# A change to a kernel

A Trainium2 kernel in raw Bass for eight cores. Each change is traced through the code before it is run; then its result is given, and at the end why.

## The inputs

From the reference program:

~~~python
D_MODEL = 2048
BATCH = 32
SEQ = 256
DEPTH = 2
DEC_BATCH = 2
DEC_SEQ = 1024
GRID_W = 64
D_MIX = D_MODEL
D_A = D_MIX // 2
D_B = D_MIX // 4
D_C = D_MIX - D_A - D_B
LRU_BLOCKS = 8
LRU_BW = D_A // LRU_BLOCKS
LRU_C = 8.0
CONV_A_W = 4
FNET_GROUPS = 4
FNET_GW = D_B // FNET_GROUPS
CONV_C_W = 31
D_IN = 2 * D_A + D_B + 2 * D_C
D_FF = ((8 * D_MODEL + 3 * 256 - 1) // (3 * 256)) * 256
N_MOD = 6
EPS = 1e-6
def setup_inputs(seed: int = 0) -> dict:
    key = jax.random.key(seed)
    ks = jax.random.split(key, 32)
    f32 = jnp.float32
    def nrm(k, shape, scale):
        return jax.random.normal(k, shape, f32) * scale
    a0 = jax.random.uniform(ks[12], (DEPTH, 2, D_A), f32, minval=0.9, maxval=0.999)
    return {
        "x_prompt": nrm(ks[0], (BATCH, SEQ, D_MODEL), 1.0),
        "x_sample": nrm(ks[1], (DEC_BATCH, DEC_SEQ, D_MODEL), 1.0),
        "c": nrm(ks[2], (DEC_BATCH, D_MODEL), 1.0),
        "state_lru": nrm(ks[3], (DEC_BATCH, DEPTH, 2, D_A), 1.0),
        "c_ctx": nrm(ks[4], (D_MODEL,), 1.0),
        "w_mod": nrm(ks[5], (DEPTH, D_MODEL, N_MOD * D_MODEL), 0.5 * D_MODEL ** -0.5),
        "b_mod": nrm(ks[6], (DEPTH, N_MOD * D_MODEL), 0.02),
        "norm_mix": 1.0 + nrm(ks[7], (DEPTH, D_MODEL), 0.02),
        "norm_ffn": 1.0 + nrm(ks[8], (DEPTH, D_MODEL), 0.02),
        "w_in": nrm(ks[9], (DEPTH, D_MODEL, D_IN), D_MODEL ** -0.5),
        "conv_a_w": nrm(ks[10], (DEPTH, CONV_A_W, D_A), CONV_A_W ** -0.5),
        "conv_a_b": nrm(ks[11], (DEPTH, D_A), 0.02),
        "lru_wa": nrm(ks[13], (DEPTH, 2, LRU_BLOCKS, LRU_BW, LRU_BW), LRU_BW ** -0.5),
        "lru_ba": nrm(ks[14], (DEPTH, 2, D_A), 0.02),
        "lru_wx": nrm(ks[15], (DEPTH, 2, LRU_BLOCKS, LRU_BW, LRU_BW), LRU_BW ** -0.5),
        "lru_bx": nrm(ks[16], (DEPTH, 2, D_A), 0.02),
        "lru_lam": jnp.log(a0) - jnp.log1p(-a0),
        "conv_c_w": nrm(ks[17], (DEPTH, CONV_C_W, D_C), CONV_C_W ** -0.5),
        "conv_c_b": nrm(ks[18], (DEPTH, D_C), 0.02),
        "ln_c_g": 1.0 + nrm(ks[19], (DEPTH, D_C), 0.02),
        "ln_c_b": nrm(ks[20], (DEPTH, D_C), 0.02),
        "out_norm": 1.0 + nrm(ks[21], (DEPTH, D_MIX), 0.02),
        "w_out": nrm(ks[22], (DEPTH, D_MIX, D_MODEL), D_MIX ** -0.5),
        "w_gu": nrm(ks[23], (DEPTH, D_MODEL, 2 * D_FF), D_MODEL ** -0.5),
        "w_down": nrm(ks[24], (DEPTH, D_FF, D_MODEL), D_FF ** -0.5),
        "final_norm": 1.0 + nrm(ks[25], (D_MODEL,), 0.02),
    }
~~~

## The kernel

This version passes the check below. Parts that the changes do not touch are left out, as marked.

~~~python
import math
from contextlib import ExitStack
import numpy as np
import concourse.bass as bass
import concourse.mybir as mybir
from concourse.bass_utils import run_bass_kernel_spmd
F32 = mybir.dt.float32
BF16 = mybir.dt.bfloat16
AF = mybir.ActivationFunctionType
ALU = mybir.AluOpType
D = 2048
NT = 1280
SEG = 256
NSEG = 5
L = 2
D_A, D_B, D_C = 1024, 512, 512
# ... lines 17 to 20 left out
CH = [(0, 512), (512, 512), (1024, 256)]
CHSEG = [(0, 2), (2, 2), (4, 1)]
CJ = [0, 0, 1]
BLK = 4096
XW, MW = 21790, 10240
FTO = [0, 1, 2, 3, 4, 5, 6, 7, 8, 9, 13, 14, 15, 10, 11, 12]
# ... lines 27 to 36 left out
NPV = _o
# ... lines 38 to 113 left out
def ffn_of(b):
    if b[0] == "mod":
        return 0 if b[1] or b[2] >= 40 else None
    return b[1] if b[0] in ("gu", "down", "down5") else None
class Sig:
    def __init__(self, sem, counts):
        self.sem, self.counts, self.n = sem, counts, 0
    def inc(self, *key, by=1):
        self.n += by
        self.counts[key] = self.n
        return self.sem, by
# ... lines 125 to 138 stand in the diff
class Signals:
    def __init__(self, nc, es, counts):
        self.of = {n: Sig(es.enter_context(nc.semaphore("s_" + n)), counts.setdefault(n, {})) for n in SIGNALS}
    def __getitem__(self, n):
        return self.of[n]
def build_once(counts):
# ... lines 145 to 148 left out
    main = {b: i for i, b in enumerate(b for b in blocks if b[0] != "P")}
    nmain = len(main)
    dr = {}
    dr["xT"] = nc.dram_tensor("xT", [128, 16, NT], F32, kind="ExternalInput").ap()
    dr["post"] = nc.dram_tensor("post", [128, 640], F32, kind="ExternalInput").ap()
    dr["cv"] = nc.dram_tensor("cv", [128, 32], F32, kind="ExternalInput").ap()
    dr["h0"] = nc.dram_tensor("h0", [128, L * 2 * 8 * NSEG], F32, kind="ExternalInput").ap()
    dr["mask"] = nc.dram_tensor("mask", [128, 4], F32, kind="ExternalInput").ap()
# ... lines 157 to 162 stand in the diff
    dr["st"] = nc.dram_tensor("st", [128, L * 2 * 8 * NSEG], F32, kind="ExternalOutput").ap()
    dr["xs"] = nc.dram_tensor("xs", [128, 16, NT], F32).ap()
    with ExitStack() as es:
        def sb(name, shape, dt):
            return es.enter_context(nc.sbuf_tensor("sb_" + name, shape, dt))
        xr = sb("x", [128, XW], F32)
        hbr = sb("hb", [128, 10240], F32)
        mr = sb("m", [128, MW], F32)
        wr = sb("wr", [128, 3, BLK], BF16)
        pv = sb("pv", [128, NPV], F32)
        modv = sb("modv", [128, L, 96, 2], F32)
        Amod = sb("Amod", [128, L, 2, 16, 2], F32)
# ... lines 175 to 179 left out
        stout = sb("stout", [128, L * 2 * 8 * NSEG], F32)
        maskt = sb("maskt", [128, 4], F32)
        cst = sb("cst", [128, 4], F32)
        ones = sb("ones", [128, 128], BF16)
        dsm = sb("dsm", [128, 1280], BF16)
# ... lines 185 to 190 stand in the diff
        def f32(reg, off, *shape):
            ap = reg[:, off:off + int(np.prod(shape))]
            return ap.rearrange("p (a b) -> p a b", a=shape[0], b=shape[1]) if len(shape) == 2 else ap
        def b16(reg, off, *shape):
            n = int(np.prod(shape))
# ... lines 196 to 202 left out
        post = f32(xr, 21150, 640)
        hb = b16(hbr, 0, 16, NT)
# ... lines 205 to 216 left out
        sq2 = b16(xr, 5120, 2, NT)
        vcs = [f32(xr, 13455, NT), f32(xr, 14735, NT), f32(hbr, 2560, NT), f32(hbr, 3840, NT)]
        T1 = f32(xr, 18590, NT)
        var, mean = f32(hbr, 0, NT), f32(hbr, 1280, NT)
        vpads = [b16(mr, 7680, NSEG, 286), b16(mr, 8395, NSEG, 286)]
        mA, mB, mC = b16(mr, 0, 8, NT), b16(mr, 5120, 4, NT), b16(mr, 7680, 4, NT)
# ... lines 223 to 230 stand in the diff
            return pv[:, PV_OFF[(name, l)]:PV_OFF[(name, l)] + n]
        def modc(l, i, kt, j):
            return modv[:, l, i * 16 + kt, j:j + 1]
# ... lines 234 to 262 left out
        bank_of = {}
        @block.sync
        def _(sp):
# ... lines 266 to 270 left out
            sp.dma_start(out=h0t[:], in_=dr["h0"]).then_inc(*S["h0"].inc(by=16))
            sp.dma_start(out=maskt[:], in_=dr["mask"]).then_inc(*S["mk"].inc(by=16))
            for l in range(L):
                src = dr["xT"] if l == 0 else dr["xs"]
                sp.wait_ge(*S["mA"].at(l, 7))
                if l:
                    sp.wait_ge(*S["xst"].at(15, 2))
                for kt in (0, 1, 2, 3, 5, 6, 7, 8, 9):
                    sp.dma_start(out=x[:, kt, :], in_=src[:, kt, :]).then_inc(*S["xin%d" % kt].inc(1 + l, by=16))
                sp.wait_ge(*S["cs"].at(("A", l), 7, 2))
                sp.dma_start(out=x[:, 4, :], in_=src[:, 4, :]).then_inc(*S["xin4"].inc(1 + l, by=16))
                sp.wait_ge(*S["glu"].at(l, 3, 2))
                for kt in (13, 14, 15):
                    sp.dma_start(out=x[:, kt, :], in_=src[:, kt, :]).then_inc(*S["xin%d" % kt].inc(1 + l, by=16))
                sp.wait_ge(*S["mC"].at(l, 1))
                for kt in (10, 11, 12):
                    sp.dma_start(out=x[:, kt, :], in_=src[:, kt, :]).then_inc(*S["xin%d" % kt].inc(1 + l, by=16))
                for c, (t0, W) in enumerate(CH):
                    for kt in range(16):
# ... lines 290 to 293 left out
                        else:
                            sp.wait_ge(*S["fin"].at(kt, c))
                            sp.dma_start(out=dr["yT"][:, kt, t0:t0 + W],
                                         in_=x[:, kt, t0:t0 + W]).then_inc(*S["yout"].inc(kt, c, by=16))
            sp.wait_ge(*S["st"].at(L - 1, 7, 1))
            sp.dma_start(out=dr["st"], in_=stout[:]).then_inc(*S["yout"].inc("st", by=16))
            sp.wait_ge(*S["yout"].at("st"))
# ... lines 301 to 306 stand in the diff
                    l, n = b[1], b[2]
                    if l or n >= 2:
                        pn = 8 * l + n - 2
                        pool.wait_ge(*S["gate"].at(pn // 8, pn % 8, 5, 1))
                    pool.dma_start(out=lruwb[:, n % 2, :],
                                   in_=dr["lruw"][l * 8 + n]).then_inc(*S["lw%d" % (n % 2)].inc(l, n, by=16))
# ... lines 313 to 319 left out
                src = dr["pstr"][b[2]] if b[0] == "P" else dr["ws"][main[b]]
                pool.dma_start(out=wblk(b, n // 128 if n % 512 else 8),
                               in_=src[:, 0:n].rearrange("p (a b) -> p a b", a=n // 128 if n % 512 else 8,
# ... lines 323 to 329 stand in the diff
                ring_at[ring] = i + 1
                bk = RINGS[ring][i % len(RINGS[ring])]
                if owner[bk] is not None:
                    pe.wait_ge(*owner[bk])
                owner[bk] = release
                bank_of[key] = bk
                return bk
            def group(bank, W, pairs, col=0):
                out = ps[:, bank, col:col + W]
                for i, (lt, rh) in enumerate(pairs):
                    ins = pe.matmul(out, lt, rh, start=(i == 0), stop=(i == len(pairs) - 1))
# ... lines 341 to 343 left out
            def mods(l, *at):
                for ml, b in mods_after(l, at):
# ... lines 346 to 353 left out
                    if (ml, b) == (1, 0):
                        pe.wait_ge(*S["modv"].at(0, 3, 1))
                    for tl in range(2):
# ... lines 357 to 380 stand in the diff
                pe.wait_ge(*landed(b))
                for c, (t0, W) in enumerate(CH):
                    if n == 0:
                        pe.wait_ge(*S["hb"].at(l, 0, c, 15))
                    bk = take("main", ("xa", l, n, c), S["xpad"].at(l, n, c))
                    dense(bk, W, t0, bv, 0, hb, 16).then_inc(*S["xa"].inc(l, n, c))
# ... lines 387 to 406 left out
                            bk = take("main", ("y", l, tile, s), S["ycp"].at(l, tile, s))
# ... lines 408 to 414 left out
                    bk = take("main", ("inb", l, tile, c), S["xbt"].at(l, tile, c))
# ... lines 416 to 424 left out
                    bk = take("main", ("p1", l, h, tile), S["mB"].at(l, h, tile))
# ... lines 426 to 467 left out
            def conv_c(l, j):
# ... lines 469 to 471 left out
                pe.wait_ge(*S["vph"].at(l, j, 1))
                for c, (t0, W) in enumerate(CH):
                    g0, ng = CHSEG[c]
                    bk = take("four", ("cc", l, j, c), S["vc"].at(l, j, c))
                    group(bk, W, [(bv[:, t, :], vpads[j % 2][:, g0:g0 + ng, t:t + 256])
# ... lines 477 to 482 stand in the diff
                mods(l, "C", 0)
                conv_c(l, 0)
                in_c(l, 2)
                mods(l, "C", 1)
                conv_c(l, 1)
                in_c(l, 3)
                mods(l, "C", 2)
# ... lines 490 to 507 stand in the diff
                    t0, W = CH[c]
                    b = ("out1", l, q)
                    bv = wblk(b, 12)
                    if i == 0:
                        pe.wait_ge(*S["msc"].at(l, "B", 3))
                        pe.wait_ge(*S["msc"].at(l, "A", 7))
                    if i % 6 == 0:
                        pe.wait_ge(*landed(b))
                    bk = take("four", ("op", l, i), S["xup"].at(l, "out1", i))
                    col = fl * 128
# ... lines 518 to 529 stand in the diff
                bvs = [wblk((kind, l, r), 4) for r in range(2)]
                if kind == "outC":
                    pe.wait_ge(*S["msc"].at(l, "C", 3))
                for c, (t0, W) in enumerate(CH):
                    for ft in range(16):
                        if c == 0 and ft % 8 == 0:
                            pe.wait_ge(*landed((kind, l, ft // 8)))
                        if kind == "down5" and ft == 0:
                            pe.wait_ge(*S["actb"].at(l, NHT - 1, c))
                        bk = take("four", ("tp", l, kind, c, ft), S["xup"].at(l, kind, c, ft))
                        dense(bk, W, t0, bvs[ft // 8], 128 * (ft % 8), rhs, 4).then_inc(*S["tp"].inc(l, kind, c, ft))
# ... lines 541 to 548 stand in the diff
                    for tl in range(nk):
                        t = q * 8 + tl
# ... lines 551 to 563 left out
                    for i in range(48):
# ... lines 565 to 571 left out
                        bk = take("seven", ("dn", l, q, i), S["xup"].at(l, ("F", q), i))
                        dense(bk, W, t0, wblk(b, 8), 128 * fl, actb, nk).then_inc(*S["dn"].inc(l, q, i))
            pe.wait_ge(*S["init"].at())
# ... lines 575 to 580 stand in the diff
                stage_ab(l)
                stage_c(l)
                stage_out(l)
                tail_pass(l, "outC", mC, ("nf", l))
# ... lines 585 to 587 left out
        def _(act):
            def square(tag, i, c, k, src):
                W = CH[c][1]
                act.activation(out=sqb[:, k % 2, 0:W], in_=src, func=AF.Square, scale=1.0).then_inc(*S["sq"].inc(tag, i, c))
            def norm_square(tag, c, i):
                t0, W = CH[c]
                if c or i >= 2:
                    pk = 16 * c + i - 2
# ... lines 596 to 612 stand in the diff
                               scale=-1.0).then_inc(*S["lrup"].inc(l, 0))
                act.wait_ge(*S["lrup"].at(l, 0))
                act.activation(out=lrup[:, l, 2, :], in_=lrup[:, l, 2, :], func=AF.Ln, scale=1.0,
                               bias=cst[:, 1:2]).then_inc(*S["lrup"].inc(l, 1))
# ... lines 617 to 689 left out
            def glu_gate(l, j, c):
# ... lines 691 to 694 left out
                act.activation(out=T1[:, t0:t0 + W], in_=ps[:, bank_of[("incv", l, j, c, 1)], 0:W], func=AF.Tanh,
                               scale=0.5).then_inc(*S["tg"].inc(l, j, c))
            def conv_out(l, j, c):
                t0, W = CH[c]
                act.wait_ge(*S["cc"].at(l, j, c))
                act.activation(out=vcs[j][:, t0:t0 + W], in_=ps[:, bank_of[("cc", l, j, c)], 0:W], func=AF.Identity,
                               scale=0.5, bias=pvc("ccb", l, j)).then_inc(*S["vc"].inc(l, j, c))
# ... lines 702 to 710 stand in the diff
                               scale=1.0).then_inc(*S["sq"].inc(tag, i))
            def stage_c(l):
# ... lines 713 to 720 left out
                group_square(l, "B", 0)
                group_square(l, "B", 1)
                glu_gate(l, 2, 0)
                group_square(l, "B", 2)
# ... lines 725 to 777 stand in the diff
                        act.wait_ge(*S["xup"].at(l, kind, c, i))
                        norm_square(tag, c, i)
                    root(tag, c, 16)
                    if c and to is not None:
# ... lines 782 to 810 left out
            for l in range(L):
                stage_ab(l)
                stage_c(l)
                stage_out(l)
                tail_pass(l, "outC", ("nf", l), (l, 1))
                ffn(l)
# ... lines 817 to 826 stand in the diff
                dve.wait_ge(*S["mod"].at(l, {0: 31, 2: 63, 1: 79, 3: 95}[part] if l == 0 else 95))
                for j in range(2):
                    dve.tensor_tensor(out=modv[:, l, f0:f1, j], in0=pm[:, f0:f1, j],
                                      in1=pv[:, PV_OFF[("bmod", l)] + f0:PV_OFF[("bmod", l)] + f1],
# ... lines 831 to 847 left out
            def add_pos(kt, at):
# ... lines 849 to 851 left out
                else:
                    tb = post[:, 128 + (kt - 8) * 64:192 + (kt - 8) * 64].unsqueeze(1).to_broadcast([128, 16, 64])
                dve.wait_ge(*S["xin%d" % kt].at(at))
                dve.tensor_tensor(out=xv, in0=xv, in1=tb, op=ALU.add).then_inc(*S["xpos"].inc(at, kt))
            def norm(l, which, c):
# ... lines 857 to 870 stand in the diff
                dve.scalar_tensor_tensor(out=MG[g][:, i, :], in0=MG[g][:, i, :], scalar=pvc("on", l, g0 + i),
                                         in1=rstd[:, :], op0=ALU.mult, op1=ALU.mult).then_inc(*S["msc"].inc(l, g, i))
            def update(bank, gate, l, ft, c, key):
                t0, W = CH[c]
                dve.scalar_tensor_tensor(out=x[:, ft, t0:t0 + W], in0=ps[:, bank, 0:W], scalar=modc(l, gate, ft, CJ[c]),
                                         in1=x[:, ft, t0:t0 + W], op0=ALU.mult, op1=ALU.add).then_inc(*S["xup"].inc(l, *key))
# ... lines 877 to 967 left out
            def stage_c(l):
                for i in range(2):
                    dve.memset(vpads[i][:, :, 0:15], 0.0).then_inc(*S["vph"].inc(l, 4, 2 * i))
                    dve.memset(vpads[i][:, :, 271:286], 0.0).then_inc(*S["vph"].inc(l, 4, 2 * i + 1))
                dve.wait_ge(*S["vph"].at(l, 4, 3))
                glu(l, 0)
                glu(l, 1)
# ... lines 975 to 1015 stand in the diff
                for i in range(48):
                    ft, c = FTO[i // 3], i % 3
                    if c == 0:
                        if l or ft == 4 or ft > 6:
                            if l == 0:
                                add_pos(ft, 1)
                            else:
                                dve.wait_ge(*S["xin%d" % ft].at(2))
                        if l == 0:
# ... lines 1025 to 1060 stand in the diff
                    for tl in range(nk):
                        t = q * 8 + tl
                        if l == 0 and t == 4:
# ... lines 1064 to 1079 left out
                    for i in range(48):
                        ft, c = i // 3, i % 3
                        dve.wait_ge(*S["dn"].at(l, q, i))
                        update(bank_of[("dn", l, q, i)], 5, l, ft, c, (("F", q), i))
            dve.memset(cst[:, 0:1], EPS)
# ... lines 1085 to 1090 stand in the diff
                                     op1=ALU.mult).then_inc(*S["scv"].inc(1))
            dve.wait_ge(*S["scv"].at(1))
            dve.tensor_scalar(out=scv[:], in0=cvth[:], scalar1=0.5, scalar2=None,
                              op0=ALU.mult).then_inc(*S["scv"].inc(2))
            dve.wait_ge(*S["post"].at())
            for kt in range(16):
                add_pos(kt, 0)
            dve.wait_ge(*S["pv"].at())
            dve.wait_ge(*S["h0"].at())
            dve.wait_ge(*S["mk"].at())
# ... lines 1101 to 1108 stand in the diff
            for l in range(L):
                stage_ab(l)
                stage_c(l)
                stage_out(l)
# ... lines 1113 to 1119 left out
    counts = {}
# ... lines 1121 to 1127 left out
    col = (t % 64).astype(np.float32)
    nf = D // 4
# ... lines 1130 to 1132 left out
        return np.concatenate([np.sin(ang), np.cos(ang)], axis=-1)
    return np.concatenate([enc(r), enc(col)], axis=-1).astype(np.float32)
# ... lines 1135 to 1138 left out
    return np.ascontiguousarray(np.concatenate([by_row, by_col], axis=1))
# ... lines 1140 to 1165 left out
    dsm = np.zeros((128, 1280), np.float32)
# ... lines 1167 to 1172 left out
def prepare_inputs(x_prompt, x_sample, c, state_lru, c_ctx, w_mod, b_mod, norm_mix, norm_ffn, w_in,
# ... lines 1174 to 1185 left out
    pv = np.zeros((128, NPV), f32)
# ... lines 1187 to 1204 left out
    main = [b for b, begins, _ in plan() if begins and b[0] != "P"]
    ws = np.zeros((len(main), 128, BLK), f32)
    for i, b in enumerate(main):
        kind = b[0]
# ... lines 1209 to 1249 left out
    lruw = np.zeros((L * 8, 128, 512), f32)
# ... lines 1251 to 1253 left out
    p_full, p_blk, dsm = _dft_mats()
    post = _pos_table()
    pos_zero = np.zeros_like(post)
    in_maps = []
    for core in range(8):
# ... lines 1259 to 1265 left out
        cv = np.stack([_fm(cv0, 16), _fm(c_ctx, 16)], axis=-1).reshape(128, 32)
        h0 = np.zeros((128, L, 2, 8, NSEG), f32)
        if core < 2:
            for l in range(L):
                h0[:, l, 0, :, 0] = _fm(state_lru[core, l, 0], 8)
                h0[:, l, 1, :, 3] = _fm(state_lru[core, l, 1], 8)
        mask = np.zeros((128, 4), f32)
        mask[:, 0:3] = 1.0 if core < 2 else 0.0
# ... lines 1274 to 1280 stand in the diff
    f32 = np.float32
    in_maps = prepare_inputs(**inputs)
    if "nc" not in _CACHE:
# ... lines 1284 to 1292 left out
    for core in range(8):
# ... lines 1294 to 1307 left out
~~~

## The check

Each version is built for the chip and then run in the instruction-level simulator with its race detector on. The run must end, and the outputs must be finite and agree with the reference within bounds. A version can fail by a data race, a semaphore race, a deadlock, NaN or inf, wrong values, a read of memory that it has not written, or a refusal by the build. The simulator fills memory that was never written with NaN and refuses most reads of bytes that still belong to an earlier tile.

## Change 1, to the kernel above

~~~diff
--- before.py
+++ after.py
@@ -125,14 +125,14 @@
     def at(self, *key):
         return self.sem, self.counts.get(key, 1)
 SIGNALS = [
-    "pv", "cv", "h0", "mk", "dsm", "post", *("xin%d" % i for i in range(16)), *("w%d" % i for i in range(5)),
+    "pv", "cv", "h0", "mk", "dsm", "id", "post", *("xin%d" % i for i in range(16)), *("w%d" % i for i in range(5)),
     "lw0", "lw1", "yout", "xst",
     "init", "scv", "mod", "modv", "amod", "lrup", "lrupd", "scth", "xpos",
-    "sq", "cs", "rsq", "rst", "nmt", "hb",
+    "sq", "cs", "rsq", "rec", "dgr", "bc", "rst", "nmt", "hb",
     "xa", "xpad", "ph", "conv", "xcb", "gate", "th", "ex", "as2", "sqr", "ya", "gel", "u", "fix", "scan", "st",
     "hsum", "mA",
     "inb", "xbt", "y", "ycp", "p1", "mB",
-    "incv", "tg", "glu", "vph", "cc", "vc", "vcb", "vs", "lnm", "lnq", "lnv", "lsq", "lrs", "ln", "mC",
+    "incv", "tg", "glu", "vph", "cc", "vc", "vcb", "vs", "lnm", "lnq", "lnv", "ln", "mC",
     "msc", "op", "tp", "xup",
     "gu", "sil", "actb", "dn", "fin",
 ]
@@ -157,6 +157,7 @@
     dr["pv"] = nc.dram_tensor("pv", [128, NPV], F32, kind="ExternalInput").ap()
     dr["ws"] = nc.dram_tensor("ws", [nmain, 128, BLK], F32, kind="ExternalInput").ap()
     dr["pstr"] = nc.dram_tensor("pstr", [4, 128, BLK], F32, kind="ExternalInput").ap()
+    dr["id"] = nc.dram_tensor("id", [128, 128], F32, kind="ExternalInput").ap()
     dr["dsm"] = nc.dram_tensor("dsm", [128, 1280], F32, kind="ExternalInput").ap()
     dr["lruw"] = nc.dram_tensor("lruw", [L * 8, 128, 512], F32, kind="ExternalInput").ap()
     dr["yT"] = nc.dram_tensor("yT", [128, 16, NT], F32, kind="ExternalOutput").ap()
@@ -185,6 +186,9 @@
         lruwb = sb("lruwb", [128, 2, 512], BF16)
         sqb = sb("sqb", [128, 2, 512], BF16)
         rstd = sb("rstd", [128, NT], F32)
+        ident = sb("ident", [128, 128], BF16)
+        onesf = sb("onesf", [128, 128], F32)
+        rt = sb("rt", [128, 4, 10], F32)
         ps = es.enter_context(nc.psum_tensor("ps", [128, 8, 512], F32))
         S = Signals(nc, es, counts)
         block = es.enter_context(nc.Block())
@@ -223,8 +227,9 @@
         MG = {"A": mA, "B": mB, "C": mC}
         GROUPS = {"A": (8, 0), "B": (4, 8), "C": (4, 12)}
         actb = b16(mr, 0, 8, NT)
-        tmpf = f32(mr, 5120, 2, 512)
-        th = tmpf
+        th = f32(mr, 5120, 2, 512)
+        tmps = [f32(mr, 5120, 512), f32(mr, 5632, 512), rstd[:, 0:512], rstd[:, 512:1024]]
+        dg = f32(xr, 20480, 512)
         def pvc(name, l, col):
             return pv[:, PV_OFF[(name, l)] + col:PV_OFF[(name, l)] + col + 1]
         def pvs(name, l, n):
@@ -301,6 +306,7 @@
         @block.gpsimd
         def _(pool):
             held, inm = {}, set()
+            pool.dma_start(out=ident[:], in_=dr["id"]).then_inc(*S["id"].inc(by=16))
             pool.dma_start(out=dsm[:], in_=dr["dsm"]).then_inc(*S["dsm"].inc(by=16))
             for b in blocks:
                 if b[0] == "inA":
@@ -323,7 +329,7 @@
                                                          b=128 if n % 512 else n // 8)).then_inc(*S["w%d" % s].inc(*b, by=16))
         @block.tensor
         def _(pe):
-            RINGS = {"main": [0, 1, 2], "gate": [3, 4, 5, 6], "four": [0, 1, 2, 3], "acc": [4, 5, 6],
+            RINGS = {"main": [0, 1, 2], "gate": [3, 4, 5, 6], "four": [0, 1, 2, 3], "b4": [4], "b5": [5], "b6": [6],
                      "seven": [0, 1, 2, 3, 4, 5, 6]}
             def take(ring, key, release):
                 i = ring_at.get(ring, 0)
@@ -357,24 +363,51 @@
                         ft = 2 * b + tl
                         group(7, 2, [(bv[:, kt, tl * 128:(tl + 1) * 128], scv[:, kt * 2:kt * 2 + 2])
                                      for kt in range(16)], col=2 * ft).then_inc(*S["mod"].inc(ml, ft))
-            def colsum1(tag, i, n, c, W, src, first=None):
+            def tok_sums(bk, col, src, first, last):
+                nb = src.shape[1] // 128
+                for i in range(nb):
+                    ins = pe.matmul(ps[:, bk, col + 2 * i:col + 2 * i + 2], src[:, i * 128:(i + 1) * 128], ones[:, 0:2],
+                                    start=first and i == 0, stop=last and i == nb - 1)
+                return ins
+            def norm_sums(tag, c, i):
+                W = CH[c][1]
                 if i == 0:
-                    take("acc", (tag, c), S["rsq"].at(tag, c))
+                    last = ("nm", "nf").index(tag[0]) if tag[0] != "fn" else None
+                    take(("b4", "b5", "b6")[c], (tag, c),
+                         S["fin"].at(15, c) if last is None else S["nmt"].at(tag[1], last, c, 15))
                 pe.wait_ge(*S["sq"].at(tag, i, c))
-                pe.matmul(ps[:, bank_of[(tag, c)], 0:W], ones[:], src, start=(i == 0),
-                          stop=(i == n - 1)).then_inc(*S["cs"].inc(tag, i, c))
-            def norm_sums(tag, c, i):
-                t0, W = CH[c]
-                colsum1(tag, i, 16, c, W, sqb[:, i % 2, 0:W])
+                tok_sums(bank_of[(tag, c)], 0, sqb[:, i % 2, 0:W], i == 0, i == 15).then_inc(*S["cs"].inc(tag, i, c))
+            def spread(tag, c, bk):
+                W = CH[c][1]
+                pe.wait_ge(*S["dgr"].at(tag, c))
+                pe.matmul(ps[:, bk, 0:W], onesf[:], dg[:, 0:W], start=True, stop=True).then_inc(*S["bc"].inc(tag, c))
+            def norm_spread(tag, c):
+                spread(tag, c, bank_of[(tag, c)])
+            def group_spread(tag, c):
+                spread(tag, c, take("b6", ("bc", tag, c), S["rst"].at(tag, c)))
             def group_sums(l, g, i):
                 tag, nt = (g, l), GROUPS[g][0]
-                for c, (t0, W) in enumerate(CH):
-                    if i == 0:
-                        take("acc", (tag, c), S["rsq"].at(tag, c))
-                    if c == 0:
-                        pe.wait_ge(*S["sq"].at(tag, i))
-                    pe.matmul(ps[:, bank_of[(tag, c)], 0:W], ones[:], sq2[:, i % 2, t0:t0 + W], start=(i == 0),
-                              stop=(i == nt - 1)).then_inc(*S["cs"].inc(tag, i, c))
+                if i == 0:
+                    take("b4" if g == "B" else "b5", tag, S["rsq"].at(tag))
+                pe.wait_ge(*S["sq"].at(tag, i))
+                tok_sums(bank_of[tag], 0, sq2[:, i % 2, :], i == 0, i == nt - 1).then_inc(*S["cs"].inc(tag, i))
+            def ln_sums(l, j, c):
+                t0, W = CH[c]
+                if j == 0 and c == 0:
+                    take("b4", ("ln", l), S["lnv"].at(l))
+                bk = bank_of[("ln", l)]
+                pe.wait_ge(*S["vcb"].at(l, j, c))
+                tok_sums(bk, t0 // 64, sqb[:, 0, 0:W], j == 0 and c == 0, False)
+                pe.wait_ge(*S["sq"].at(("L", l), j, c))
+                tok_sums(bk, 20 + t0 // 64, sqb[:, 1, 0:W], False, j == 3 and c == 2).then_inc(*S["vs"].inc(l, j, c))
+            def c_sums(l, j, c):
+                t0, W = CH[c]
+                tag = ("C", l)
+                if j == 0 and c == 0:
+                    take("b5", tag, S["rsq"].at(tag))
+                pe.wait_ge(*S["sq"].at(tag, j, c))
+                tok_sums(bank_of[tag], t0 // 64, sqb[:, (3 * j + c) % 2, 0:W], j == 0 and c == 0,
+                         j == 3 and c == 2).then_inc(*S["cs"].inc(tag, j, c))
             def xa(l, n):
                 b = ("inA", l, n)
                 bv = wblk(b, 16)
@@ -477,6 +510,12 @@
                                   for t in range(31)]).then_inc(*S["cc"].inc(l, j, c))
                     if j == 1:
                         group_sums(l, "A", c)
+                        group_spread(("B", l), c)
+                    if j == 2:
+                        ln_sums(l, 0, c)
+                        group_spread(("A", l), c)
+                    if j == 3:
+                        ln_sums(l, 1, c)
             def stage_c(l):
                 in_c(l, 0)
                 in_c(l, 1)
@@ -490,18 +529,6 @@
                 conv_c(l, 2)
                 conv_c(l, 3)
                 mods(l, "C", 3)
-            def ln_sums(l, k):
-                c, j = k // 4, k % 4
-                t0, W = CH[c]
-                if j == 0:
-                    take("acc", ("lns", l, c), S["lnm"].at(l, c))
-                    take("acc", ("lnq", l, c), S["lnv"].at(l, c))
-                pe.wait_ge(*S["vcb"].at(l, c, j))
-                pe.matmul(ps[:, bank_of[("lns", l, c)], 0:W], ones[:], sqb[:, 0, 0:W], start=(j == 0),
-                          stop=(j == 3)).then_inc(*S["vs"].inc(l, c, j, 0))
-                pe.wait_ge(*S["sq"].at(("L", l), j, c))
-                pe.matmul(ps[:, bank_of[("lnq", l, c)], 0:W], ones[:], sqb[:, 1, 0:W], start=(j == 0),
-                          stop=(j == 3)).then_inc(*S["vs"].inc(l, c, j, 1))
             def stage_out(l):
                 for i in range(48):
                     q, fl, c = i // 6, i // 3 % 2, i % 3
@@ -518,12 +545,14 @@
                     pairs = [(bv[:, kt, col:col + 128], mA[:, kt, t0:t0 + W]) for kt in range(8)]
                     pairs += [(bv[:, 8 + kt, col:col + 128], mB[:, kt, t0:t0 + W]) for kt in range(4)]
                     group(bk, W, pairs).then_inc(*S["op"].inc(l, i))
-                    if 1 <= i <= 12:
-                        ln_sums(l, i - 1)
-                    if 26 <= i <= 37:
-                        k = i - 26
-                        t0, W = CH[k % 3]
-                        colsum1(("C", l), k // 3, 4, k % 3, W, sqb[:, k % 2, 0:W])
+                    if 1 <= i <= 6:
+                        ln_sums(l, 2 + (i - 1) // 3, (i - 1) % 3)
+                    if 11 <= i <= 16:
+                        group_spread((("mean", "lrs")[(i - 11) // 3], l), (i - 11) % 3)
+                    if 22 <= i <= 33:
+                        c_sums(l, (i - 22) // 3, (i - 22) % 3)
+                    if 38 <= i <= 40:
+                        group_spread(("C", l), i - 38)
                     if i % 6 == 5:
                         mods(l, "out1", q)
             def tail_pass(l, kind, rhs, tag):
@@ -541,8 +570,11 @@
                         if c or ft >= 3:
                             k = 16 * c + ft - 3
                             norm_sums(tag, k // 16, k % 16)
+                        if c and ft == 9:
+                            norm_spread(tag, c - 1)
                 for i in range(13, 16):
                     norm_sums(tag, 2, i)
+                norm_spread(tag, 2)
             def ffn(l):
                 for q in range(6):
                     nk = ffn_nk(q)
@@ -575,6 +607,8 @@
             for c in range(3):
                 for i in range(16):
                     norm_sums(("nm", 0), c, i)
+            for c in range(3):
+                norm_spread(("nm", 0), c)
             pe.wait_ge(*S["scv"].at(2))
             mods(0, "start")
             for l in range(L):
@@ -596,17 +630,27 @@
                     act.wait_ge(*S["cs"].at(tag, pk % 16, pk // 16))
                 square(tag, i, c, i, x[:, i, t0:t0 + W])
             def root(tag, c, n):
-                t0, W = CH[c]
-                act.wait_ge(*S["cs"].at(tag, n - 1, c))
-                act.activation(out=rstd[:, t0:t0 + W], in_=ps[:, bank_of[(tag, c)], 0:W], func=AF.Sqrt,
-                               scale=1.0 / (n * 128), bias=cst[:, 0:1]).then_inc(*S["rsq"].inc(tag, c))
+                if c is None:
+                    nb, key = 10, tag
+                    act.wait_ge(*(S["cs"].at(tag, n - 1, 2) if tag[0] == "C" else S["cs"].at(tag, n - 1)))
+                else:
+                    nb, key = CH[c][1] // 128, (tag, c)
+                    act.wait_ge(*S["cs"].at(tag, n - 1, c))
+                act.activation(out=rt[:, c or 0, 0:nb], in_=ps[:, bank_of[key], 0:2 * nb:2], func=AF.Sqrt,
+                               scale=1.0 / (n * 128),
+                               bias=cst[:, 0:1]).then_inc(*(S["rsq"].inc(tag) if c is None else S["rsq"].inc(tag, c)))
+            def spread_out(tag, c, to):
+                t0, W = CH[c]
+                act.wait_ge(*S["bc"].at(tag, c))
+                act.activation(out=to[:, t0:t0 + W], in_=ps[:, bank_of[("bc", tag, c)], 0:W], func=AF.Copy,
+                               scale=1.0).then_inc(*S["rst"].inc(tag, c))
             def shift(l, which, c):
                 si = 0 if which == 0 else 3
                 t0, W = CH[c]
                 act.wait_ge(*S["modv"].at(l, which, 1))
                 for kt in range(16):
                     act.wait_ge(*S["nmt"].at(l, which, c, kt))
-                    act.activation(out=hb[:, kt, t0:t0 + W], in_=tmpf[:, kt % 2, 0:W], func=AF.Identity, scale=1.0,
+                    act.activation(out=hb[:, kt, t0:t0 + W], in_=tmps[kt % 4][:, 0:W], func=AF.Identity, scale=1.0,
                                    bias=modc(l, si, kt, CJ[c])).then_inc(*S["hb"].inc(l, which, c, kt))
             def lru_params(l):
                 act.activation(out=lrup[:, l, 2, :], in_=pvs("lam", l, 16), func=AF.Exp,
@@ -702,9 +746,9 @@
             def group_square(l, g, i):
                 tag = (g, l)
                 if i >= 2:
-                    act.wait_ge(*S["cs"].at(tag, i - 2, 2))
+                    act.wait_ge(*S["cs"].at(tag, i - 2))
                 elif g == "A":
-                    act.wait_ge(*S["cs"].at(("B", l), i + 2, 2))
+                    act.wait_ge(*S["cs"].at(("B", l), i + 2))
                 if g == "A":
                     act.wait_ge(*S["mA"].at(l, i))
                 act.activation(out=sq2[:, i % 2, :], in_=MG[g][:, i, :], func=AF.Square,
@@ -725,53 +769,66 @@
                 glu_gate(l, 2, 1)
                 group_square(l, "B", 3)
                 glu_gate(l, 2, 2)
-                for c in range(3):
-                    root(("B", l), c, 4)
+                root(("B", l), None, 4)
                 group_square(l, "A", 0)
                 group_square(l, "A", 1)
                 for c in range(3):
                     conv_out(l, 1, c)
                     group_square(l, "A", 2 + c)
+                    spread_out(("B", l), c, rstd)
                 glu_gate(l, 3, 0)
                 group_square(l, "A", 5)
                 group_square(l, "A", 6)
                 glu_gate(l, 3, 1)
                 group_square(l, "A", 7)
                 glu_gate(l, 3, 2)
+                root(("A", l), None, 8)
+                ln_parts(l, 0, 0)
                 act.wait_ge(*S["msc"].at(l, "B", 3))
                 for c in range(3):
-                    root(("A", l), c, 8)
+                    conv_out(l, 2, c)
+                    if c < 2:
+                        ln_parts(l, 0, c + 1)
+                    else:
+                        ln_parts(l, 1, 0)
+                    spread_out(("A", l), c, rstd)
+                for c in range(3):
+                    conv_out(l, 3, c)
+                    if c < 2:
+                        ln_parts(l, 1, c + 1)
+            def ln_parts(l, j, c):
+                t0, W = CH[c]
+                act.wait_ge(*S["vc"].at(l, j, c))
+                if j or c:
+                    act.wait_ge(*S["vs"].at(l, (3 * j + c - 1) // 3, (3 * j + c - 1) % 3))
+                act.activation(out=sqb[:, 0, 0:W], in_=vcs[j][:, t0:t0 + W], func=AF.Copy,
+                               scale=1.0).then_inc(*S["vcb"].inc(l, j, c))
+                square(("L", l), j, c, 1, vcs[j][:, t0:t0 + W])
+            def stage_out(l):
                 for j in (2, 3):
                     for c in range(3):
-                        conv_out(l, j, c)
-            def stage_out(l):
-                for k in range(12):
-                    c, j = k // 4, k % 4
-                    t0, W = CH[c]
-                    act.wait_ge(*S["vc"].at(l, j, c))
-                    if k:
-                        act.wait_ge(*S["vs"].at(l, (k - 1) // 4, (k - 1) % 4, 1))
-                    act.activation(out=sqb[:, 0, 0:W], in_=vcs[j][:, t0:t0 + W], func=AF.Copy,
-                                   scale=1.0).then_inc(*S["vcb"].inc(l, c, j))
-                    square(("L", l), j, c, 1, vcs[j][:, t0:t0 + W])
-                for c, (t0, W) in enumerate(CH):
-                    act.wait_ge(*S["lnv"].at(l, c))
-                    act.activation(out=var[:, t0:t0 + W], in_=var[:, t0:t0 + W], func=AF.Sqrt, scale=1.0,
-                                   bias=cst[:, 0:1]).then_inc(*S["lsq"].inc(l, c))
+                        ln_parts(l, j, c)
+                act.wait_ge(*S["lnv"].at(l))
+                act.activation(out=rt[:, 3, :], in_=rt[:, 3, :], func=AF.Sqrt, scale=1.0,
+                               bias=cst[:, 0:1]).then_inc(*S["rsq"].inc(("lrs", l)))
+                act.wait_ge(*S["msc"].at(l, "A", 7))
+                for c in range(3):
+                    spread_out(("mean", l), c, mean)
+                for c in range(3):
+                    spread_out(("lrs", l), c, rstd)
                 for j in range(4):
                     act.wait_ge(*S["ln"].at(l, j, 1))
                     act.activation(out=mC[:, j, :], in_=vcs[j], func=AF.Silu, scale=pvc("lng", l, j),
                                    bias=pvc("lnb", l, j)).then_inc(*S["mC"].inc(l, j))
-                for k in range(12):
-                    j, c = k // 3, k % 3
-                    t0, W = CH[c]
-                    if c == 0:
-                        act.wait_ge(*S["mC"].at(l, j))
-                    if k >= 2:
-                        act.wait_ge(*S["cs"].at(("C", l), (k - 2) // 3, (k - 2) % 3))
-                    square(("C", l), j, c, k, mC[:, j, t0:t0 + W])
+                    act.wait_ge(*S["mC"].at(l, j))
+                    for c, (t0, W) in enumerate(CH):
+                        k = 3 * j + c
+                        if k >= 2:
+                            act.wait_ge(*S["cs"].at(("C", l), (k - 2) // 3, (k - 2) % 3))
+                        square(("C", l), j, c, k, mC[:, j, t0:t0 + W])
+                root(("C", l), None, 4)
                 for c in range(3):
-                    root(("C", l), c, 4)
+                    spread_out(("C", l), c, rstd)
             def tail_pass(l, kind, tag, to):
                 for c in range(3):
                     for i in range(16):
@@ -817,10 +874,29 @@
                 tail_pass(l, "down5", ("nm", 1) if l == 0 else ("fn", 0), (1, 0) if l == 0 else None)
         @block.vector
         def _(dve):
+            spreads = None
             def recip(tag, c):
-                t0, W = CH[c]
-                dve.wait_ge(*S["rsq"].at(tag, c))
-                dve.reciprocal(out=rstd[:, t0:t0 + W], in_=rstd[:, t0:t0 + W]).then_inc(*S["rst"].inc(tag, c))
+                nb = 10 if c is None else CH[c][1] // 128
+                r = rt[:, 3 if tag[0] == "lrs" else (c or 0), 0:nb]
+                key = (tag,) if c is None else (tag, c)
+                dve.wait_ge(*S["rsq"].at(*key))
+                dve.reciprocal(out=r, in_=r).then_inc(*S["rec"].inc(*key))
+                dve.wait_ge(*S["rec"].at(*key))
+            def diagonal(tag, c, r):
+                nonlocal spreads
+                nb = CH[c][1] // 128
+                if spreads is not None:
+                    dve.wait_ge(*spreads)
+                spreads = S["bc"].at(tag, c)
+                dve.tensor_tensor(out=dg[:, 0:128 * nb].rearrange("p (a b) -> p a b", a=nb, b=128),
+                                  in0=ident[:].unsqueeze(1).to_broadcast([128, nb, 128]),
+                                  in1=r.unsqueeze(2).to_broadcast([128, nb, 128]),
+                                  op=ALU.mult).then_inc(*S["dgr"].inc(tag, c))
+            def norm_prep(tag, c):
+                recip(tag, c)
+                diagonal(tag, c, rt[:, c, 0:CH[c][1] // 128])
+            def group_prep(tag, c, row=0):
+                diagonal(tag, c, rt[:, row, CH[c][0] // 128:(CH[c][0] + CH[c][1]) // 128])
             def mod_final(l, part):
                 pm = ps[:, 7, 0:192].rearrange("p (f j) -> p f j", f=96, j=2)
                 f0, f1 = {0: (0, 32), 2: (32, 48), 1: (48, 80), 3: (80, 96)}[part]
@@ -857,14 +933,17 @@
                 tag = (("nm", "nf")[which], l)
                 t0, W = CH[c]
                 dve.wait_ge(*S["amod"].at(l, which, 1))
-                dve.wait_ge(*S["rst"].at(tag, c))
+                dve.wait_ge(*S["bc"].at(tag, c))
                 for kt in range(16):
                     k = 16 * c + kt
-                    if k >= 2:
-                        dve.wait_ge(*S["hb"].at(l, which, (k - 2) // 16, (k - 2) % 16))
-                    dve.scalar_tensor_tensor(out=tmpf[:, kt % 2, 0:W], in0=x[:, kt, t0:t0 + W],
-                                             scalar=Amod[:, l, which, kt, CJ[c]:CJ[c] + 1], in1=rstd[:, t0:t0 + W],
+                    if k >= 4:
+                        dve.wait_ge(*S["hb"].at(l, which, (k - 4) // 16, (k - 4) % 16))
+                    dve.scalar_tensor_tensor(out=tmps[kt % 4][:, 0:W], in0=x[:, kt, t0:t0 + W],
+                                             scalar=Amod[:, l, which, kt, CJ[c]:CJ[c] + 1],
+                                             in1=ps[:, bank_of[(tag, c)], 0:W],
                                              op0=ALU.mult, op1=ALU.mult).then_inc(*S["nmt"].inc(l, which, c, kt))
+                    if c == 1 and kt == 3 and (l, which) != (0, 0):
+                        norm_prep(tag, 2)
             def scale_group(l, g, i):
                 nt, g0 = GROUPS[g]
                 dve.wait_ge(*S["rst"].at((g, l), 2))
@@ -975,41 +1054,38 @@
                 if l == 0:
                     mod_final(0, 2)
                 glu(l, 2)
+                recip(("B", l), None)
                 for c in range(3):
-                    recip(("B", l), c)
+                    group_prep(("B", l), c)
                 for i in range(4):
                     scale_group(l, "B", i)
                 glu(l, 3)
+                recip(("A", l), None)
                 for c in range(3):
-                    recip(("A", l), c)
+                    group_prep(("A", l), c)
                 for i in range(8):
                     scale_group(l, "A", i)
                 if l == 0:
                     for kt in (0, 1, 2, 3, 5, 6):
                         add_pos(kt, 1)
-            def ln_stats(l, c):
-                t0, W = CH[c]
-                dve.wait_ge(*S["vs"].at(l, c, 3, 1))
-                dve.tensor_scalar(out=mean[:, t0:t0 + W], in0=ps[:, bank_of[("lns", l, c)], 0:W], scalar1=1.0 / D_C,
-                                  scalar2=None, op0=ALU.mult).then_inc(*S["lnm"].inc(l, c))
-                dve.wait_ge(*S["lnm"].at(l, c))
-                dve.tensor_tensor(out=var[:, t0:t0 + W], in0=mean[:, t0:t0 + W], in1=mean[:, t0:t0 + W],
-                                  op=ALU.mult).then_inc(*S["lnq"].inc(l, c))
-                dve.wait_ge(*S["lnq"].at(l, c))
-                dve.scalar_tensor_tensor(out=var[:, t0:t0 + W], in0=ps[:, bank_of[("lnq", l, c)], 0:W], scalar=1.0 / D_C,
-                                         in1=var[:, t0:t0 + W], op0=ALU.mult,
-                                         op1=ALU.subtract).then_inc(*S["lnv"].inc(l, c))
-            def ln_recip(l, c):
-                t0, W = CH[c]
-                dve.wait_ge(*S["lsq"].at(l, c))
-                dve.reciprocal(out=rstd[:, t0:t0 + W], in_=var[:, t0:t0 + W]).then_inc(*S["lrs"].inc(l, c))
+            def ln_stats(l):
+                bk = bank_of[("ln", l)]
+                dve.wait_ge(*S["vs"].at(l, 3, 2))
+                dve.tensor_scalar(out=rt[:, 1, :], in0=ps[:, bk, 0:20:2], scalar1=1.0 / D_C, scalar2=None,
+                                  op0=ALU.mult).then_inc(*S["lnm"].inc(l))
+                dve.wait_ge(*S["lnm"].at(l))
+                dve.tensor_tensor(out=rt[:, 2, :], in0=rt[:, 1, :], in1=rt[:, 1, :],
+                                  op=ALU.mult).then_inc(*S["lnq"].inc(l))
+                dve.wait_ge(*S["lnq"].at(l))
+                dve.scalar_tensor_tensor(out=rt[:, 3, :], in0=ps[:, bk, 20:40:2], scalar=1.0 / D_C, in1=rt[:, 2, :],
+                                         op0=ALU.mult, op1=ALU.subtract).then_inc(*S["lnv"].inc(l))
             def ln_apply(l, j, h):
                 if h == 0:
-                    dve.wait_ge(*S["vc"].at(l, j, 2))
+                    dve.wait_ge(*S["rst"].at(("mean", l), 2))
                     dve.tensor_tensor(out=vcs[j], in0=vcs[j], in1=mean, op=ALU.subtract).then_inc(*S["ln"].inc(l, j, 0))
                 else:
                     dve.wait_ge(*S["ln"].at(l, j, 0))
-                    dve.wait_ge(*S["lrs"].at(l, 2))
+                    dve.wait_ge(*S["rst"].at(("lrs", l), 2))
                     dve.tensor_tensor(out=vcs[j], in0=vcs[j], in1=rstd[:, :], op=ALU.mult).then_inc(*S["ln"].inc(l, j, 1))
             def stage_out(l):
                 dve.wait_ge(*S["modv"].at(l, 2, 1))
@@ -1025,36 +1101,42 @@
                             dve.wait_ge(*S["xpos"].at(1, ft))
                     dve.wait_ge(*S["op"].at(l, i))
                     update(bank_of[("op", l, i)], 2, l, ft, c, ("out1", i))
-                    if i in (5, 9, 13):
-                        ln_stats(l, (i - 5) // 4)
-                    if i in (15, 17, 18):
-                        ln_recip(l, {15: 0, 17: 1, 18: 2}[i])
-                    if 19 <= i <= 26:
-                        ln_apply(l, (i - 19) // 2, (i - 19) % 2)
-                    if 40 <= i <= 42:
-                        recip(("C", l), i - 40)
-                    if 43 <= i <= 46:
-                        scale_group(l, "C", i - 43)
+                    if i == 7:
+                        ln_stats(l)
+                    if i == 8:
+                        recip(("lrs", l), None)
+                    if 9 <= i <= 14:
+                        group_prep((("mean", "lrs")[(i - 9) // 3], l), (i - 9) % 3, (1, 3)[(i - 9) // 3])
+                    if 17 <= i <= 24:
+                        ln_apply(l, (i - 17) // 2, (i - 17) % 2)
+                    if i == 35:
+                        recip(("C", l), None)
+                    if 36 <= i <= 38:
+                        group_prep(("C", l), i - 36)
+                    if 42 <= i <= 45:
+                        scale_group(l, "C", i - 42)
             def tail_pass(l, kind, gate, tag, to):
                 for c in range(3):
                     for ft in range(16):
                         dve.wait_ge(*S["tp"].at(l, kind, c, ft))
                         update(bank_of[("tp", l, kind, c, ft)], gate, l, ft, c, (kind, c, ft))
+                        if c and ft == 5:
+                            norm_prep(tag, c - 1)
                     if c:
-                        recip(tag, c - 1)
                         after(c - 1, to)
-                recip(tag, 2)
                 after(2, to)
             def after(c, to):
                 if to is not None:
                     norm(*to, c)
                     return
                 t0, W = CH[c]
-                dve.wait_ge(*S["rst"].at(("fn", 0), c))
+                dve.wait_ge(*S["bc"].at(("fn", 0), c))
                 for kt in range(16):
                     dve.scalar_tensor_tensor(out=x[:, kt, t0:t0 + W], in0=x[:, kt, t0:t0 + W], scalar=pvc("fn", 0, kt),
-                                             in1=rstd[:, t0:t0 + W], op0=ALU.mult,
+                                             in1=ps[:, bank_of[(("fn", 0), c)], 0:W], op0=ALU.mult,
                                              op1=ALU.mult).then_inc(*S["fin"].inc(kt, c))
+                    if c == 1 and kt == 3:
+                        norm_prep(("fn", 0), 2)
             def ffn(l):
                 for q in range(6):
                     nk = ffn_nk(q)
@@ -1085,6 +1167,7 @@
             dve.memset(cst[:, 1:2], 1.0)
             dve.memset(cst[:, 2:3], 0.0)
             dve.memset(stout[:], 0.0)
+            dve.memset(onesf[:], 1.0)
             dve.memset(ones[:], 1.0).then_inc(*S["init"].inc())
             dve.wait_ge(*S["scth"].at())
             dve.scalar_tensor_tensor(out=cvth[:], in0=cvth[:], scalar=1.0, in1=cvt[:], op0=ALU.add,
@@ -1101,8 +1184,9 @@
             dve.wait_ge(*S["dsm"].at())
             for l in range(L):
                 lru_params(l)
+            dve.wait_ge(*S["id"].at())
             for c in range(3):
-                recip(("nm", 0), c)
+                norm_prep(("nm", 0), c)
             mod_final(0, 0)
             for c in range(3):
                 norm(0, 0, c)
@@ -1274,7 +1358,7 @@
         in_maps.append({
             "xT": xT, "post": post if core < 2 else pos_zero, "cv": np.ascontiguousarray(cv),
             "h0": np.ascontiguousarray(h0.reshape(128, -1)), "mask": mask, "pv": pv, "ws": ws,
-            "pstr": p_full if core < 2 else p_blk, "dsm": dsm, "lruw": lruw,
+            "pstr": p_full if core < 2 else p_blk, "dsm": dsm, "id": np.eye(128, dtype=f32), "lruw": lruw,
         })
     return in_maps
 def kernel(**inputs):
~~~

### Trace

1. Hunks in order.
- `SIGNALS`: adds `id`, `rec`, `dgr`, `bc`; drops `lsq`, `lrs`.
- DRAM and SBUF: adds `id`, `ident`, `onesf`, `rt`.
- Views: `tmps` (two slots in `mr`, two in `rstd`), `dg` at `xr` 20480.
- Pool: loads `ident`.
- PE: rings b4, b5, b6 replace `acc`; `tok_sums`, `spread`, `ln_sums` and `c_sums` are new; `group_sums` is rekeyed.
- `conv_c`, `stage_out`, `tail_pass` and the PE start gain spreads.
- ACT: `root` writes `rt`; `spread_out` and `ln_parts` are new; `shift` rotates four slots.
- DVE: `recip`, `diagonal`, `norm`, `ln_stats` and `after` change, and `onesf` gets a memset.
- Host: supplies an identity.

2. Space. The new tensors take 256 + 512 + 160 = 928 bytes per partition. The printed allocations are:
- `x` 87160, `hb` 40960, `m` 40960, `wr` 24576: together 193656.
- `modv` 1536, `Amod` 512, `stout` 640, `maskt` and `cst` 32, `ones` 256, `dsm` 2560, `lruwb` 2048, `sqb` 2048, `rstd` 5120: together 208408.

`NPV` and lines 175 to 179 are left out, so the total cannot be formed against the roughly 208 KiB (212992 bytes) that the Trainium skill's SBUF page gives as usable. This stays open without a finding.

3. First norm. Does a spread overwrite its own sums too early? For ("nm", 0), c = 0, the PE takes bank 4. Sixteen `tok_sums` fill columns 0 to 7, and `root` reads `0:2 * nb:2` (four columns) into `rt[:, 0, 0:4]`. DVE `recip` waits `rsq` and then its own `rec`; `diagonal` fills `dg` and raises `dgr`. The PE waits `dgr` before the start=True matmul into bank 4. The chain from the read to the overwrite is complete. For c = 1, `diagonal` waits the `bc` of c = 0 through `spreads`, so the single `dg` buffer is guarded too.

4. First matmul group in a bank. `tok_sums` starts only on block 0 of the first call. The other column pairs find their bits cleared by that start and overwrite; later calls add. The PSUM page of the Trainium skill describes this as a workable idiom on disjoint columns. `ln_sums` does the same: start at j = 0, c = 0 only, with columns 0 to 19 for sums and 20 to 39 for squares. The sums are sound.

5. `onesf`: memset on DVE before the `ones` memset that raises `init`, and the PE waits `init` ahead of its work. `ident`: the Pool DMA raises `id`, which DVE waits before `norm_prep`. Both are written before the first read.

6. `tmps`. Slots 2 and 3 lie in `rstd`. For k >= 4 DVE waits the `hb` of k - 4, which is the ACT read of that same slot. `in1` now comes from PSUM, so `rstd` is not needed as an input. Closed by `S["hb"].at(l, which, (k - 4) // 16, (k - 4) % 16)`.

7. Stage C progress. At c = 0 of conv 1 the PE needs `dgr` of B. DVE reaches it after `glu(l, 2)` and `rsq`, and ACT reaches `root` after `glu_gate(l, 2, 2)`. `spread_out(("B", l), 0, rstd)` then follows `group_square(l, "A", 2)`, whose wait on `cs` ("A", 0) is met by `group_sums(l, "A", 0)`, issued just before the spread. At c = 1 the b6 ring waits `rst` of c = 0, which is then reachable. No cycle shows in the printed lines.

8. Every reader of a rekeyed signal. `group_sums` formerly did `S["cs"].inc(tag, i, c)` and now does `S["cs"].inc(tag, i)`. For A the keys run from (("A", l), 0) to (("A", l), 7). In ACT, `group_square` and `root` were rekeyed to match. The sync queue's line is outside every hunk and still reads:
`sp.wait_ge(*S["cs"].at(("A", l), 7, 2))`
Does that key still exist? `inc` stores `self.counts[key]` under (("A", l), 7), a two-element key. The sync line looks up three elements. A three-element key is still made for "nm", "nf", "fn" and C, but not for A.

9. What value results? `at` returns `self.counts.get(key, 1)`. The missing key yields 1 on every build pass, not only the first. `cs` reaches 1 at the very first `norm_sums`, (("nm", 0), i = 0, c = 0), before layer 0 begins. So the wait passes at once.

10. What did it guard? The next line loads `x[:, 4, :]`, words 5120 to 6399 of `xr`. `sq2 = b16(xr, 5120, 2, NT)` holds 2 × 1280 bf16, that is 1280 words: also 5120 to 6399. The two areas coincide exactly.

11. Timing at l = 0. Sync waits `mA` (0, 7), the end of the LRU stage. It issues nine row loads, then the row 4 load immediately. ACT writes `sq2` in `group_square(l, "B", 0)` to ("B", 3), and ("A", 0) to ("A", 7), all in stage C. The A squares themselves wait `mA`, and the PE reads `sq2` afterwards in `group_sums`. A square for A 7 comes only after `glu_gate(l, 3, 1)`.

Could another earlier wait in the sync queue cover it? Before it stand only `mA` at (l, 7) and, for l = 1, `xst`. Neither follows the A squares. The later wait on `glu` (l, 3, 2) comes after the row 4 load. Nothing orders the DMA write against ACT's writes or the PE's reads.

12. The rest, briefly. `spread_out` for A waits `msc` B 3 before reusing `rstd`, and the spreads for mean and lrs wait `msc` A 7. ACT's C squares lag `cs` by two, with matching keys for `c_sums`. The layer 1 load of row 4 repeats the fault.

13. Weighing. The lost wait holds on every schedule, since the looked-up value is a constant 1. The detector should meet it in layer 0's stage C, when the row 4 DMA and the `sq2` squares share bytes with no order between them. Wrong values would follow from the same cause (squares overwriting row 4, or row 4 entering the sums), but the race should be reported first. The unsummed SBUF total is the lesser risk. Forecast: a data race.

Verdict before the run: it fails with a data race (chance of passing: 4 in 100).

### Result

The version failed with a data race.

~~~text
RaceCondition: Single-core race (core 0)
WRITE(sb_x) without proper synchronization with prior op WRITE(sb_x) that updates s_xin4 to 32, but this WRITE only waited on s_xin4 >= 16. The prior op is SDMA packets on HWDGE queue of SP (qSPDynamicHW) engines 0,1,2,3,4,5,6,7,8,9,10,11,12,13,14,15 (#30 on engine 0).
Prior Instruction I-78 :  SP DMACopy out=[dt.float32@sb_x_set+5120:[[21790, 128], [1, 1280]]] in=[dt.float32@xT_set+5120:[[20480, 128], [1, 1280]]] queue=qSPDynamicHW mode=Copy oob_is_err=True cce_op=AluOpType.bypass single_packet=False ant_dge_precooked=True  update:S[s_xin4]+=16
Current Instruction I-27103 : ACT Activation out=[dt.bfloat16@sb_x_set+10240:[[43580, 128], [1, 1280]]] in=[dt.bfloat16@sb_m_set+10240:[[20480, 128], [1, 1280]], 0, 1, 0] func=ActivationFunctionType.Square  update:S[s_sq]++1
~~~

## Trying a fix

Steps 8 to 11 found this fault. I-78 reloads words 5120 to 6399 of sb_x in layer 0 and raises s_xin4 to 32. I-27103 reads mB row 0, so it is the first B square into sq2. ACT had only seen s_xin4 >= 16.

~~~diff
--- before.py
+++ after.py
@@ -283,5 +283,5 @@
                 for kt in (0, 1, 2, 3, 5, 6, 7, 8, 9):
                     sp.dma_start(out=x[:, kt, :], in_=src[:, kt, :]).then_inc(*S["xin%d" % kt].inc(1 + l, by=16))
-                sp.wait_ge(*S["cs"].at(("A", l), 7, 2))
+                sp.wait_ge(*S["cs"].at(("A", l), 7))
                 sp.dma_start(out=x[:, 4, :], in_=src[:, 4, :]).then_inc(*S["xin4"].inc(1 + l, by=16))
                 sp.wait_ge(*S["glu"].at(l, 3, 2))
~~~

The two-part key exists, so SP holds the row 4 load until the PE has summed the last A square. That also follows every B square and every read of sq2, in both layers. No bytes or counts are added, and no printed A sum needs row 4, so no cycle is seen. The remaining risk is a second fault later in the run, such as dg at word 20480 meeting a view on a left-out line. Chance of passing: 80 in 100.

The patched version passed the check.

The run confirms that the two-part key orders the row 4 load after the squares and sums in `sq2`; the patched version was not run on a chip. The patch cures the fault and gives up no part of the change: the overlap of this load with the A sums was never safe. The risk that the forecast put on left-out lines around `dg` did not show. `return self.sem, self.counts.get(key, 1)` remains, and would hide the next lost key.

## Why change 1 failed

The deciding rule is the code's: `at` counts a missing key as 1, also once the counts are known. Before the change the sync line looked up the key that the PE made for the last chunk of the last A sum. As the PE's matmuls complete in program order, that count followed every read of `sq2`, and with it the squares read.

On a chip, harm is likely (not run): the early load lands in the squares' buffer, so either row 4 or the sums are corrupted.

The trace in hindsight. The forecast before the run was right. Steps 8 to 11 decided it, and they hold. The recounts hold: 5120 to 6399 for both areas, 193656 and 208408 bytes for the printed allocations, 928 bytes of growth. Step 7 said "No cycle shows in the printed lines"; the passing run of the patched version bears that out. It also settles the SBUF total left open in step 2, whose remaining sizes are in left-out lines. Step 1 has two slips on which nothing turns: it calls `ln_sums` new, though the old kernel had `ln_sums(l, k)` and the change rewrites it, and it lists `diagonal` as changed, though the change adds it.

To carry over. When a change alters or removes a key that a signal's increments use, check every wait on that signal, on queues outside the diff too, above all where a missing key silently falls back to a count of 1.
